# A change to a kernel

A Trainium2 kernel in Tile. Each change is traced through the code before it is run; then its result is given, and at the end why.

## The inputs

From the reference program:

~~~python
D_MODEL = 2048
BATCH = 1
SEQ = 256
DEPTH = 2
N_MIXERS = 2
HEAD_DIM = 128
EPS = 1e-6
FOX_HEADS = D_MODEL // HEAD_DIM
FOX_BLOCK = 128
DIL_PATTERNS = ((128, 1), (512, 4), (2048, 16))
N_GROUPS = len(DIL_PATTERNS)
DIL_SPAN = 128
DIL_HEADS = D_MODEL // (2 * HEAD_DIM)
DIL_V_DIM = D_MODEL // DIL_HEADS
ALIBI_MAX_EXP = 8.0
D_FF = 4 * D_MODEL
N_FOX_LAYERS = (DEPTH + 1) // 2
N_DIL_LAYERS = DEPTH // 2
kernel_name = "fox_dilated_hybrid_trunk"
_drawn_inputs = setup_inputs
def setup_inputs(seed: int = 0) -> dict:
    key = jax.random.key(seed)
    ks = jax.random.split(key, 16)
    D = D_MODEL
    nrm = lambda k, shape, fan_in: jax.random.normal(k, shape, jnp.float32) * fan_in ** -0.5
    x = jax.random.normal(ks[0], (BATCH, SEQ, D), jnp.float32)
    fox_qkv = nrm(ks[1], (N_FOX_LAYERS, D, 3 * FOX_HEADS * HEAD_DIM), D)
    fox_fg = 0.1 * nrm(ks[2], (N_FOX_LAYERS, D, FOX_HEADS), D)
    fox_w_in = jnp.concatenate([fox_qkv, fox_fg], axis=-1)
    fox_b_f = 3.0 + 0.1 * jax.random.normal(ks[3], (N_FOX_LAYERS, FOX_HEADS), jnp.float32)
    fox_q_gain = 1.0 + 0.02 * jax.random.normal(ks[4], (N_FOX_LAYERS, HEAD_DIM), jnp.float32)
    fox_k_gain = 1.0 + 0.02 * jax.random.normal(ks[5], (N_FOX_LAYERS, HEAD_DIM), jnp.float32)
    fox_w_out = nrm(ks[6], (N_FOX_LAYERS, FOX_HEADS * HEAD_DIM, D), FOX_HEADS * HEAD_DIM)
    dil_cols = 2 * N_GROUPS * DIL_HEADS * HEAD_DIM + DIL_HEADS * DIL_V_DIM
    dil_w_in = nrm(ks[7], (N_DIL_LAYERS, D, dil_cols), D)
    dil_q_gain = 1.0 + 0.02 * jax.random.normal(ks[8], (N_DIL_LAYERS, N_GROUPS, HEAD_DIM), jnp.float32)
    dil_k_gain = 1.0 + 0.02 * jax.random.normal(ks[9], (N_DIL_LAYERS, N_GROUPS, HEAD_DIM), jnp.float32)
    dil_w_out = nrm(ks[10], (N_DIL_LAYERS, DIL_HEADS * DIL_V_DIM, D), DIL_HEADS * DIL_V_DIM)
    mix_norm_g = 1.0 + 0.02 * jax.random.normal(ks[11], (DEPTH, D), jnp.float32)
    mlp_norm_g = 1.0 + 0.02 * jax.random.normal(ks[12], (DEPTH, D), jnp.float32)
    mlp_w_up = nrm(ks[13], (DEPTH, D, D_FF), D)
    mlp_w_down = nrm(ks[14], (DEPTH, D_FF, D), D_FF)
    return {"x": x, "fox_w_in": fox_w_in, "fox_b_f": fox_b_f, "fox_q_gain": fox_q_gain,
            "fox_k_gain": fox_k_gain, "fox_w_out": fox_w_out, "dil_w_in": dil_w_in,
            "dil_q_gain": dil_q_gain, "dil_k_gain": dil_k_gain, "dil_w_out": dil_w_out,
            "mix_norm_g": mix_norm_g, "mlp_norm_g": mlp_norm_g,
            "mlp_w_up": mlp_w_up, "mlp_w_down": mlp_w_down}
def setup_inputs(seed=0):
    import zlib
    import numpy as np
    out = dict(_drawn_inputs(seed))
    spreads = {}
    factors = {'fox_b_f': 23.272,
     'fox_q_gain': 8.0,
     'fox_k_gain': 8.0,
     'dil_q_gain': 8.0,
     'dil_k_gain': 8.0,
     'mix_norm_g': 4.687}
    for name, (base, spread) in spreads.items():
        noise = np.random.default_rng([zlib.crc32(name.encode()), seed]).standard_normal(out[name].shape)
        drawn = base * np.exp(spread * noise) if base else spread * noise
        out[name] = __import__('jax').numpy.asarray(drawn.astype(out[name].dtype))
    for name, factor in factors.items():
        out[name] = (out[name] * factor).astype(out[name].dtype)
    return out
~~~

## The kernel

This version passes the check below.

~~~python
import math
from contextlib import ExitStack
import concourse.bass as bass
import concourse.tile as tile
from concourse import mybir
from concourse.masks import make_identity
from concourse._compat import with_exitstack
F32 = mybir.dt.float32
F32R = mybir.dt.float32r
I32 = mybir.dt.int32
AF = mybir.ActivationFunctionType
ALU = mybir.AluOpType
AX = mybir.AxisListType
PSUM = bass.MemoryType.PSUM
P = 128
D = 2048
S = 256
NT = S // P
NC = 512
NX = D // NC
KC = D // P
DFF = 4 * D
FH = 16
DH = 8
EPS = 1e-6
BIG = 1e30
SCALE = 128.0 ** -0.5
DILATION = (1, 4, 16)
SPAN = 128
N_SLOPES = 3 * DH
RAW_BUFS = 5
W_BUFS = 5
W_SUB = 2
RAW_SUB = 2
CUT = 12
S_BUFS = 5
class Jobs:
    def __init__(self):
        self.now = 0
        self.live = []
        self.done = set()
        self.running = False
    def spawn(self, gen):
        self.live.append([self.now, None, gen])
        if not self.running:
            self._run()
    def _run(self):
        self.running = True
        for job in list(self.live):
            while job[0] <= self.now and (job[1] is None or job[1] in self.done):
                try:
                    got = next(job[2])
                except StopIteration:
                    self.live.remove(job)
                    break
                if isinstance(got, int):
                    job[0], job[1] = self.now + got, None
                    if not got:
                        continue
                else:
                    job[1] = got
        self.running = False
    def tick(self):
        self.now += 1
        self._run()
    def need(self, key):
        tries = 0
        while key not in self.done:
            self.tick()
            tries += 1
            assert tries < 10000, key
@with_exitstack
def trunk(ctx: ExitStack, tc, x, fox_w_in, fox_b_f, fox_q_gain, fox_k_gain, fox_w_out, dil_w_in,
          dil_q_gain, dil_k_gain, dil_w_out, mix_norm_g, mlp_norm_g, mlp_w_up, mlp_w_down, out):
    nc = tc.nc
    jobs = Jobs()
    const = ctx.enter_context(tc.tile_pool(name="const", bufs=1))
    act = ctx.enter_context(tc.tile_pool(name="act", bufs=1))
    wpool = ctx.enter_context(tc.tile_pool(name="wpool", bufs=1))
    work = ctx.enter_context(tc.tile_pool(name="work", bufs=1))
    small = ctx.enter_context(tc.tile_pool(name="small", bufs=8))
    dram = ctx.enter_context(tc.tile_pool(name="dram", bufs=1, space=bass.MemoryType.DRAM))
    ps_acc = ctx.enter_context(tc.tile_pool(name="ps_acc", bufs=4, space=PSUM))
    ps_tp = ctx.enter_context(tc.tile_pool(name="ps_tp", bufs=2, space=PSUM))
    ps_sc = ctx.enter_context(tc.tile_pool(name="ps_sc", bufs=2, space=PSUM))
    warm = small.tile([P, 1], F32, tag="warm", name="warm", bufs=1)
    nc.gpsimd.memset(warm, 0.0)
    nc.scalar.activation(warm, warm, AF.Exp)
    ident = const.tile([P, P], F32, name="ident")
    make_identity(nc, ident)
    mhalf = const.tile([P, 8], F32, name="mhalf")
    nc.gpsimd.memset(mhalf, -0.5)
    spare = ps_sc.tile([P, P], F32, tag="sc", name="spare")
    def wake(times):
        for _ in range(times):
            nc.tensor.transpose(spare, ident, ident)
    wake(8)
    gain = const.tile([P, 4 * KC + 8], F32, name="gain")
    MLP_G, FOX_G, DIL_G = 2 * KC, 4 * KC, 4 * KC + 2
    def gain_rows(name, sources, queue=nc.sync):
        rows = work.tile([2 * KC, P], F32, tag="s", name=name, bufs=S_BUFS)
        at = 0
        for src in sources:
            queue.dma_start(rows[at:at + src.shape[0], :], src)
            at += src.shape[0]
        return rows[0:at, :]
    def gain_columns(name, rows, at):
        n = rows.shape[0]
        ps = ps_tp.tile([P, 512], F32, tag="tp", name=f"ps_{name}")
        nc.tensor.transpose(ps[:, :n], rows, ident[:n, :n])
        return nc.vector.tensor_copy(gain[:, at:at + n], ps[:, :n])
    per_chunk = "l (c p) -> (l c) p"
    mix_rows = gain_rows("g_mix", [mix_norm_g.rearrange(per_chunk, p=P)], nc.gpsimd)
    xt = [act.tile([P, NT, NC], F32, tag=f"x{n}", name=f"x{n}") for n in range(NX)]
    xv = x[0].rearrange("(t p) d -> p t d", p=P)
    bf = const.tile([P, FH], F32, name="bf")
    wfs = work.tile([P, KC, 2 * FH], F32R, tag="t1", name="wfs")
    tables = {}
    def distances():
        di = work.tile([P, 3 * P], I32, tag="s", name="di", bufs=S_BUFS)
        nc.gpsimd.iota(di[:, 0:P], pattern=[[-1, P]], base=0, channel_multiplier=1)
        nc.gpsimd.iota(di[:, P:3 * P], pattern=[[-1, 2 * P]], base=P, channel_multiplier=1)
        return di
    def more_constants():
        yield 9
        wf = work.tile([P, KC, FH], F32, tag="t2", name="wf")
        with behind(issued["load"]):
            nc.sync.dma_start(wf, fox_w_in[0][:, 3 * D:3 * D + FH].rearrange("(c p) n -> p c n", p=P))
            nc.sync.dma_start(bf, fox_b_f.to_broadcast([P, FH]))
            qk_rows = gain_rows("g_qk", [fox_q_gain, fox_k_gain, dil_q_gain[0], dil_k_gain[0]])
            mlp_rows = gain_rows("g_mlp", [mlp_norm_g.rearrange(per_chunk, p=P)])
        di = distances()
        yield 6
        with behind(*issued["n0"]):
            nc.scalar.copy(wfs[:, :, 0:FH], wf)
            nc.vector.tensor_sub(wfs[:, :, FH:2 * FH], wf, wfs[:, :, 0:FH].bitcast(F32))
        jobs.done.add("wf")
        yield 1
        gain_columns("g_qk", qk_rows, FOX_G)
        for c in (FOX_G, DIL_G, DIL_G + 1, DIL_G + 2):
            nc.vector.tensor_scalar_mul(gain[:, c:c + 1], gain[:, c:c + 1], SCALE)
        yield 1
        gain_columns("g_mlp", mlp_rows, MLP_G)
        yield 1
        mask = work.tile([P, 3 * P], F32, tag="t0", name="mask")
        nc.vector.tensor_copy(mask, di)
        nc.vector.tensor_scalar(mask, mask, 0.0, None, ALU.is_ge)
        nc.vector.tensor_scalar(mask, mask, BIG, -BIG, ALU.mult, ALU.add)
        tables["mask"] = mask
        jobs.done.add("mask")
    def dilation_tables():
        di = distances()
        yield 2
        df = work.tile([P, 3 * P], F32, tag="s", name="df", bufs=S_BUFS)
        nc.vector.tensor_copy(df, di)
        for g, r in enumerate(DILATION):
            t = work.tile([P, 3 * P], F32, tag=f"t{g}", name=f"dist{g}")
            ok = work.tile([P, 3 * P], F32, tag="s", name=f"ok{g}", bufs=S_BUFS)
            nc.vector.tensor_scalar(ok, df, 0.0, None, ALU.is_ge)
            nc.vector.tensor_scalar(t, df, float(SPAN * r), None, ALU.is_le)
            nc.vector.tensor_mul(ok, ok, t)
            yield 1
            if r > 1:
                ri = work.tile([P, 3 * P], I32, tag="s", name=f"ri{g}", bufs=S_BUFS)
                nc.vector.tensor_scalar(ri, di, r - 1, None, ALU.bitwise_and)
                nc.vector.tensor_copy(t, ri)
                nc.vector.tensor_scalar(t, t, 0.0, None, ALU.is_equal)
                nc.vector.tensor_mul(ok, ok, t)
                yield 1
            nc.vector.tensor_mul(t, df, ok)
            nc.vector.tensor_scalar(ok, ok, -BIG, BIG, ALU.mult, ALU.add)
            nc.vector.tensor_add(t, t, ok)
            tables[g] = t
            jobs.done.add(("table", g))
            yield 1
    plan = []
    def add(w, rows, cols):
        for r in range(rows[0], rows[1], RAW_SUB * P):
            plan.append((w, r, cols))
    def add_pair(*chunks):
        for rows in ((0, CUT * P), (CUT * P, D)):
            for w, cols in chunks:
                add(w, rows, cols)
    def add_out(w):
        add_pair(*((w, [(n * NC, NC)]) for n in range(2)))
        for n in range(2, NX):
            add(w, (0, D), [(n * NC, NC)])
    for j in range(4):
        for part in range(3):
            add(fox_w_in[0], (0, D), [(part * D + j * NC, NC)])
    add_out(fox_w_out[0])
    def add_mlp(l):
        for b in range(4):
            if b == 0:
                add_pair(*((mlp_w_up[l], [(n * NC, NC)]) for n in range(2)))
            for n in range(0 if b else 2, 4):
                add(mlp_w_up[l], (0, D), [(b * D + n * NC, NC)])
            for n in range(NX):
                add(mlp_w_down[l], (b * D, (b + 1) * D), [(n * NC, NC)])
    add_mlp(0)
    for q4 in range(4):
        heads = [[(c, 2 * P), (3 * DH * P + c, 2 * P)] for c in (g * DH * P + q4 * 2 * P for g in range(3))]
        value = [(6 * DH * P + q4 * NC, NC)]
        if q4 == 0:
            add_pair((dil_w_in[0], value), (dil_w_in[0], heads[0]))
        for cols in heads[1:] if q4 == 0 else heads + [value]:
            add(dil_w_in[0], (0, D), cols)
    add_out(dil_w_out[0])
    add_mlp(1)
    issued = {}
    def behind(*instructions):
        stack = ExitStack()
        for i in instructions:
            stack.enter_context(tc.issue_after(getattr(i, "ins", i)))
        return stack
    def move(dst, src):
        with behind(issued["load"]):
            return nc.sync.dma_start(dst, src)
    def hold(first):
        if "held" not in issued:
            return ExitStack()
        with behind(issued["gained"]):
            nc.vector.memset(first, 0.0)
        return behind(*([issued["load"]] if issued["held"] == [] else []))
    state = {"raw": 0, "split": 0}
    raws, splits = [], []
    def load():
        i = state["raw"]
        if i >= len(plan):
            return
        w, r, cols = plan[i]
        t = wpool.tile([P, RAW_SUB, NC], F32, tag="raw", name=f"raw{i}", bufs=RAW_BUFS)
        at = 0
        for c, width in cols:
            src = w[r:r + RAW_SUB * P, c:c + width].rearrange("(c p) n -> p c n", p=P)
            if i:
                with hold(t[:, 0, 0:1]):
                    issued["load"] = nc.sync.dma_start(t[:, :, at:at + width], src)
            else:
                for part, queue in enumerate((nc.sync, nc.scalar)):
                    queue.dma_start(t[:, part, at:at + width], src[:, part, :])
            at += width
        raws.append(t)
        state["raw"] += 1
    def split():
        i = state["split"]
        per = RAW_SUB // W_SUB
        if i >= len(plan) * per:
            return
        raw = raws[i // per][:, (i % per) * W_SUB:(i % per + 1) * W_SUB, :]
        hi = wpool.tile([P, W_SUB, NC], F32R, tag="wh", name=f"wh{i}", bufs=W_BUFS)
        lo = wpool.tile([P, W_SUB, NC], F32R, tag="wl", name=f"wl{i}", bufs=W_BUFS)
        with behind(*([issued["gained"]] if i == 0 else issued.get("n0", []) if i < 2 * W_BUFS else [])):
            for part in ([slice(0, 1), slice(1, 2)] if i < 1 else [slice(0, W_SUB)]):
                issued["cast"] = nc.scalar.copy(hi[:, part, :], raw[:, part, :])
                issued["cut"] = nc.vector.tensor_sub(lo[:, part, :], raw[:, part, :], hi[:, part, :].bitcast(F32))
        splits.append((hi, lo))
        state["split"] += 1
        if state["raw"] == (i + 1) // per + RAW_BUFS - 1:
            load()
    def in_turn(w, apart=NC // 2):
        return w.rearrange("p (b h n) -> p b n h", n=apart, h=2)
    def by_column(acc, apart=NC // 2):
        return acc.rearrange("p (b n h) -> p b h n", n=apart, h=2)
    def halves(t, apart=NC // 2):
        return t.rearrange("p (b h n) -> p b h n", n=apart, h=2)
    used = [0]
    def sums():
        return [ps_acc.tile([P, NC], F32, tag="acc", name=f"acc{used[0]}_{t}") for t in range(NT)]
    def product_steps(acc, keys, lhs, steps):
        for k in steps:
            jobs.need(keys(k))
            i = k % W_SUB
            hi, lo = (in_turn(w[:, i, :]) for w in splits[used[0]])
            ah, al = lhs(k)
            for t in range(NT):
                tok = slice(t * P, (t + 1) * P)
                first, last = k == 0, k == KC - 1
                nc.tensor.matmul(acc[t], ah[:, tok], hi, start=first, stop=False)
                nc.tensor.matmul(acc[t], ah[:, tok], lo, start=False, stop=False)
                issued["product"] = nc.tensor.matmul(acc[t], al[:, tok], hi, start=False, stop=last)
            if i == W_SUB - 1:
                used[0] += 1
                split()
            jobs.tick()
    def product(keys, lhs, post):
        acc = sums()
        product_steps(acc, keys, lhs, range(KC))
        jobs.spawn(post(acc))
    def in_pair(new, steps, posts):
        banks = []
        for n in range(2):
            banks.append(new(n))
            steps(banks[n], range(CUT))
        for n in range(2):
            steps(banks[n], range(CUT, KC))
            jobs.spawn(posts[n](banks[n]))
    def last_product(keys, lhs, ready):
        parts = [(0, slice(0, NC)), (1, slice(0, S)), (1, slice(S, NC))]
        acc = [ps_acc.tile([P, NC], F32, tag="acc", name=f"last{x}") for x in range(len(parts))]
        begin = used[0]
        steps = [(k, x) for k in range(KC // 2) for x in range(len(parts))]
        steps += [(k, x) for x in range(len(parts)) for k in range(KC // 2, KC)]
        for k, x in steps:
            jobs.need(keys(k))
            t, cols = parts[x]
            hi, lo = (in_turn(w[:, k % W_SUB, :])[:, 0, cols.start // 2:cols.stop // 2, :]
                      for w in splits[begin + k // W_SUB])
            ah, al = lhs(k)
            tok = slice(t * P, (t + 1) * P)
            first, last = k == 0, k == KC - 1
            to = acc[x][:, 0:cols.stop - cols.start]
            nc.tensor.matmul(to, ah[:, tok], hi, start=first, stop=False)
            nc.tensor.matmul(to, ah[:, tok], lo, start=False, stop=False)
            nc.tensor.matmul(to, al[:, tok], hi, start=False, stop=last)
            if last:
                ready(to, t, cols)
            if k < KC // 2 and x == len(parts) - 1:
                if k % W_SUB == W_SUB - 1:
                    split()
                jobs.tick()
    def transposed_steps(banks, keys, both, steps):
        for k in steps:
            jobs.need(keys(k))
            i = k % W_SUB
            hi, lo = splits[used[0]]
            tokens = both(k)
            for b in range(NC // P):
                col = slice(b * P, (b + 1) * P)
                def main(first, last):
                    issued["product"] = nc.tensor.matmul(
                        banks[b], hi[:, i, col], in_turn(tokens.rearrange("p x s -> p (x s)"), P // 2), start=first, stop=last)
                def rest():
                    nc.tensor.matmul(banks[b][:, 0:S], lo[:, i, col], in_turn(tokens[:, 0, :], P // 2), start=False, stop=False)
                if k == 0:
                    main(True, False)
                    rest()
                else:
                    rest()
                    main(False, k == KC - 1)
            if i == W_SUB - 1:
                used[0] += 1
                split()
            jobs.tick()
    hT = {}
    rstd = {}
    def norm_begin(tag):
        rstd[tag] = small.tile([P, NT], F32, tag="rstd", name=f"rstd_{tag}", bufs=2)
        hT[tag] = [None] * (KC // 2)
        return small.tile([P, NT, NX], F32, tag="ssp", name=f"ssp_{tag}", bufs=2)
    def transposed_by_dma(tag, col, n):
        tiles = []
        for t in range(NT):
            tile_ = work.tile([P, NC], F32, tag="w", name=f"turned_{tag}_{n}_{t}", bufs=5)
            blocks = dram.tile([4, 32, 4, P], F32, tag="blocks", name=f"blocks_{tag}_{n}_{t}", bufs=4)
            nc.vector.transpose(tile_.rearrange("p (j b r) -> p b j r", j=4, b=4),
                                xt[n][:, t, :].rearrange("p (b j c) -> p b j c", j=4, c=32))
            for i in range(4):
                move(blocks[:, :, i, :].rearrange("j c x -> c j x"),
                     tile_[32 * i:32 * i + 32].rearrange("p (j x) -> p j x", j=4))
            tiles.append((tile_, blocks))
        yield 3
        for tile_, blocks in tiles:
            move(tile_, blocks.rearrange("j c i x -> (j c) (i x)"))
        yield 6
        for half in range(2):
            pr = n * 2 + half
            both = act.tile([P, 2, 2, S], F32R, tag="hT", name=f"hT_{tag}_{pr}", bufs=KC // 2)
            for i in range(2):
                gc = gain[:, col + pr * 2 + i:col + pr * 2 + i + 1]
                for t in range(NT):
                    src = tiles[t][0].rearrange("p (i b r) -> p b i r", i=4, b=4)[:, half * 2 + i]
                    hi, lo = (both[:, i, x, t * P:(t + 1) * P].rearrange("p (i r) -> p i r", i=4) for x in range(2))
                    with behind(issued["cast"]):
                        on_act = nc.scalar.activation(hi, src, AF.Copy, scale=gc)
                    with behind(issued["cut"]):
                        on_dve = nc.vector.scalar_tensor_tensor(lo, src, gc, hi.bitcast(F32), ALU.mult, ALU.subtract)
            issued[tag, pr] = issued[tag] = on_act, on_dve
            hT[tag][pr] = both
            jobs.done.add((tag, pr))
            yield 1
    def norm_chain(tag, col, n, ssp, wait, later):
        yield wait
        if tag != "n0":
            yield from transposed_by_dma(tag, col, n)
        else:
            for half in range(2):
                pr = n * 2 + half
                pt = ps_tp.tile([P, 2, S], F32, tag="tp", name=f"ptx_{tag}_{pr}")
                with behind(*([issued["product"]] if "product" in issued else [])):
                    for i in range(2):
                        for t in range(NT):
                            c = (half * 2 + i) * P
                            issued["transposed"] = nc.tensor.transpose(
                                pt[:, i, t * P:(t + 1) * P], xt[n][:, t, c:c + P], ident)
                both = act.tile([P, 2, 2, S], F32R, tag="hT", name=f"hT_{tag}_{pr}", bufs=KC // 2)
                for i in range(2):
                    gc = gain[:, col + pr * 2 + i:col + pr * 2 + i + 1]
                    on_act = nc.scalar.activation(both[:, i, 0, :], pt[:, i, :], AF.Copy, scale=gc)
                    on_dve = nc.vector.scalar_tensor_tensor(both[:, i, 1, :], pt[:, i, :], gc,
                                                            both[:, i, 0, :].bitcast(F32), ALU.mult, ALU.subtract)
                issued[tag, pr] = issued[tag] = on_act, on_dve
                hT[tag][pr] = both
                jobs.done.add((tag, pr))
                yield 1
        yield later
        with behind(issued["cast"]):
            for t in range(NT):
                junk = work.tile([P, NC], F32, tag="w", name=f"junk_{tag}_{n}_{t}", bufs=5)
                nc.scalar.activation(junk, xt[n][:, t, :], AF.Square, accum_out=ssp[:, t, n:n + 1])
        jobs.done.add((tag, "n", n))
        if n == NX - 1:
            for m in range(NX):
                yield (tag, "n", m)
            ms = small.tile([P, NT], F32, tag="ms", name=f"ms_{tag}", bufs=2)
            rstd[tag, 2] = small.tile([P, NT], F32, tag="rstd2", name=f"rstd2_{tag}", bufs=2)
            nc.vector.tensor_reduce(ms, ssp, AX.X, ALU.add)
            nc.vector.tensor_scalar(ms, ms, 1.0 / D, EPS, ALU.mult, ALU.add)
            nc.gpsimd.tensor_tensor(rstd[tag], ms, mhalf[:, :NT], ALU.pow)
            nc.vector.tensor_mul(rstd[tag, 2], rstd[tag], rstd[tag])
            jobs.done.add((tag, "rstd"))
    def lhs_h(tag):
        def get(k):
            both = hT[tag][k // 2]
            return both[:, k % 2, 0, :], both[:, k % 2, 1, :]
        return get
    def keys_h(tag):
        return lambda k: (tag, k // 2)
    def qk_chain(acc, tag, key, parts):
        yield (tag, "rstd")
        sq = []
        for t in range(NT):
            s = work.tile([P, NC], F32, tag="w", name=f"sq_{key}_{t}", bufs=5)
            nc.scalar.activation(halves(s), by_column(acc[t]), AF.Square, scale=rstd[tag][:, t:t + 1])
            sq.append(s)
        ss = small.tile([P, NT, 4], F32, tag="ss", name=f"ss_{key}")
        for t in range(NT):
            nc.vector.tensor_reduce(ss[:, t, :], sq[t].rearrange("p (h d) -> p h d", h=4), AX.X, ALU.add)
        nc.vector.tensor_scalar(ss, ss, 1.0 / P, EPS, ALU.mult, ALU.add)
        rq = small.tile([P, NT, 4], F32, tag="rq", name=f"rq_{key}")
        nc.gpsimd.tensor_tensor(rq, ss, mhalf.rearrange("p (t h) -> p t h", t=NT), ALU.pow)
        yield 3
        qn = []
        for t in range(NT):
            nc.vector.tensor_scalar_mul(rq[:, t, :], rq[:, t, :], rstd[tag][:, t:t + 1])
            q = work.tile([P, 4, P], F32, tag="w", name=f"qn_{key}_{t}", bufs=5)
            nc.vector.tensor_mul(q.rearrange("p (h g) d -> p h g d", h=2),
                                 acc[t].rearrange("p (g d h) -> p h g d", h=2, g=2),
                                 rq[:, t, :].rearrange("p (h g) -> p h g", h=2).unsqueeze(3).to_broadcast([P, 2, 2, P]))
            qn.append(q)
        turns = []
        for t in range(NT):
            turned = sq[t].rearrange("p (j h r) -> p j h r", j=4, h=4)
            nc.vector.transpose(turned.rearrange("p j h r -> p h j r"),
                                qn[t].rearrange("p h (j c) -> p h j c", c=32))
            blocks = dram.tile([4, 32, 4, P], F32, tag="blocks", name=f"blocks_{key}_{t}", bufs=4)
            for i in range(4):
                move(blocks[:, :, i, :].rearrange("j c x -> c j x"), sq[t][32 * i:32 * i + 32].rearrange("p (j x) -> p j x", j=4))
            turns.append(blocks)
        yield 4
        for t in range(NT):
            move(qn[t], turns[t].rearrange("j c i x -> (j c) (i x)").rearrange("p (h d) -> p h d", h=4))
        yield 7
        for t in range(NT):
            yield 2
            for n, (c, nh, gcol, (whole, hi, lo)) in enumerate(parts):
                keys = hi.shape[2] == S
                src = qn[t].rearrange("p i (h r) -> p h i r", h=4)[:, c // P:c // P + nh]
                to = sq[0].rearrange("p (n i x) -> p n i x", n=2, i=2)[:, n] if t else whole
                with behind(issued["cast"]):
                    nc.scalar.activation(to.rearrange("p h (i r) -> p h i r", i=4), src, AF.Copy, scale=gain[:, gcol:gcol + 1])
                if t == 0 and not keys:
                    continue
                at = slice(t * P, (t + 1) * P) if keys else slice(0, P)
                a, b = (x[:, :, at].rearrange("p i (h n) -> p i h n", h=2) for x in (hi, lo))
                of = to.rearrange("p i (n h) -> p i h n" if keys else "p i (h n) -> p i h n", h=2)
                nc.scalar.copy(a, of)
                with behind(issued["cut"]):
                    nc.vector.tensor_sub(b, of, a.bitcast(F32))
        jobs.done.add(key)
    def v_chain(acc, tag, key, dst):
        yield (tag, "rstd")
        whole, v_hi, v_lo = dst
        by_rstd = [rstd[tag][:, t:t + 1] for t in range(NT)]
        nc.scalar.activation(halves(v_hi), by_column(acc[0]), AF.Copy, scale=by_rstd[0])
        nc.vector.scalar_tensor_tensor(halves(v_lo), by_column(acc[0]), by_rstd[0], halves(v_hi).bitcast(F32),
                                       ALU.mult, ALU.subtract)
        nc.scalar.activation(halves(whole), by_column(acc[1]), AF.Copy, scale=by_rstd[1])
        jobs.done.add(key)
        yield 0
    oT = {}
    def by_token(po):
        return po[:, 0:S].rearrange("p (n b) -> p b n", b=2)
    def pv(pt_sb, vt, cols, o_hi, o_lo, name):
        for i, c in enumerate(cols):
            if i:
                yield 1
            po = ps_sc.tile([P, 512], F32, tag="sc", name=f"po_{name}_{i}")
            whole, v_hi, v_lo = vt
            p_hi, p_lo, p_whole = pt_sb
            with behind(issued["product"]):
                for v, p, first in ((v_hi, p_hi, True), (v_hi, p_lo, False), (v_lo, p_hi, False)):
                    nc.tensor.matmul(po[:, 0:S], v[:, c:c + P], p.rearrange("p (b n) -> p n b", b=2), start=first, stop=False)
                nc.tensor.matmul(by_token(po)[:, 1], whole[:, c:c + P], p_whole, start=False, stop=True)
            hi, lo = (o.rearrange("p (b n) -> p b n", b=2) for o in (o_hi[i], o_lo[i]))
            nc.scalar.copy(hi, by_token(po))
            nc.vector.tensor_sub(lo, by_token(po), hi.bitcast(F32))
    def p_turned(p, name):
        turned = work.tile([P, 4, 3, 32], F32, tag="s", name=f"turned_{name}", bufs=S_BUFS)
        nc.vector.transpose(turned.rearrange("p j b r -> p b j r"), p.rearrange("p (b j c) -> p b j c", b=3, c=32))
        blocks = dram.tile([4, 32, 4, 3 * 32], F32, tag="pblocks", name=f"pblocks_{name}", bufs=4)
        for i in range(4):
            move(blocks[:, :, i, :].rearrange("j c x -> c j x"),
                 turned[32 * i:32 * i + 32].rearrange("p j b r -> p j (b r)"))
        yield 4
        move(turned.rearrange("p i b r -> p (i b r)"), blocks.rearrange("j c i x -> (j c) (i x)"))
        yield 5
        return turned
    def p_split(turned, name):
        p_hi, p_lo = (work.tile([P, S], F32R, tag=f"pT{x}", name=f"pT{x}_{name}", bufs=2) for x in "hl")
        first = turned.rearrange("p i b r -> p b i r")[:, 0:2]
        hi, lo = (x.rearrange("p (b i r) -> p b i r", b=2, i=4) for x in (p_hi, p_lo))
        with behind(issued["cast"]):
            nc.scalar.copy(hi, first)
        with behind(issued["cut"]):
            nc.vector.tensor_sub(lo, first, hi.bitcast(F32))
        return p_hi, p_lo, turned[:, :, 2, :]
    def p_transposed(p, name):
        pt = ps_tp.tile([P, 3 * P], F32, tag="tp", name=f"ptp_{name}")
        for b in range(3):
            nc.tensor.transpose(pt[:, b * P:(b + 1) * P], p[:, b * P:(b + 1) * P], ident)
        p_hi, p_lo = (work.tile([P, S], F32R, tag=f"pT{x}", name=f"pT{x}_{name}", bufs=2) for x in "hl")
        p_whole = work.tile([P, P], F32, tag="s", name=f"pTw_{name}", bufs=S_BUFS)
        nc.scalar.copy(p_hi, pt[:, 0:S])
        nc.vector.tensor_sub(p_lo, pt[:, 0:S], p_hi.bitcast(F32))
        nc.scalar.copy(p_whole, pt[:, S:3 * P])
        return p_hi, p_lo, p_whole
    def heads_pair(name, slot, keys):
        whole = work.tile([P, 2, P], F32, tag=f"qkw{slot}", name=f"{name}w", bufs=1)
        hi, lo = (work.tile([P, 2, S if keys else P], F32R, tag=f"{'k' if keys else 'q'}{x}{slot}",
                            name=f"{name}{x}", bufs=1) for x in "hl")
        return whole, hi, lo
    def values(name):
        whole = work.tile([P, NC], F32, tag="vw", name=f"{name}w", bufs=1)
        v_hi, v_lo = (work.tile([P, NC], F32R, tag=f"v{x}", name=f"{name}{x}", bufs=1) for x in "hl")
        return whole, v_hi, v_lo
    def scores(ps, t, q, k, i):
        (q_whole, q_hi, q_lo), (k_whole, k_hi, k_lo) = q, k
        if t == 0:
            nc.tensor.matmul(ps[:, 0:P], q_whole[:, i, :], k_whole[:, i, :], start=True, stop=True)
            return
        for x, (a, b) in enumerate(((q_hi, k_hi), (q_hi, k_lo), (q_lo, k_hi))):
            nc.tensor.matmul(ps[:, P:3 * P], a[:, i, :], in_turn(b[:, i, :], P // 2), start=x == 0, stop=x == 2)
    c_q = const.tile([P, NT, FH], F32, name="c_q")
    negc = dram.tile([FH, 3 * P], F32, tag="negc", name="negc", bufs=1)
    def gate(tag):
        pf = ps_sc.tile([2 * FH, S], F32, tag="sc", name="pf")
        for k in range(KC):
            for x, h in enumerate(lhs_h(tag)(k)):
                nc.tensor.matmul(pf, wfs[:, k, :], h, start=k + x == 0, stop=k + x == KC)
        jobs.spawn(gate_chain(tag, pf))
    def gate_chain(tag, pf):
        yield (tag, "rstd")
        tri = work.tile([P, P], F32, tag="s", name="tri", bufs=S_BUFS)
        nc.gpsimd.memset(tri, 1.0)
        nc.gpsimd.affine_select(out=tri, in_=tri, compare_op=ALU.is_ge, fill=0.0, base=0,
                                pattern=[[1, P]], channel_multiplier=-1)
        ones = work.tile([P, P], F32, tag="s", name="ones", bufs=S_BUFS)
        nc.gpsimd.memset(ones, 1.0)
        f = work.tile([2 * FH, S], F32, tag="s", name="g_f", bufs=S_BUFS)
        nc.vector.tensor_copy(f, pf)
        yield 3
        pft = ps_sc.tile([P, NT, 2 * FH], F32, tag="sc", name="pft")
        for t in range(NT):
            nc.tensor.transpose(pft[:, t, :], f[:, t * P:(t + 1) * P], ident[:2 * FH, :2 * FH])
        z = small.tile([P, NT, FH], F32, tag="g_z", name="g_z", bufs=1)
        for t in range(NT):
            r = rstd[tag][:, t:t + 1]
            nc.vector.scalar_tensor_tensor(z[:, t, :], pft[:, t, 0:FH], r, bf, ALU.mult, ALU.add)
            nc.vector.scalar_tensor_tensor(z[:, t, :], pft[:, t, FH:2 * FH], r, z[:, t, :], ALU.mult, ALU.add)
        neg = small.tile([P, NT, FH], F32, tag="g_n", name="g_n", bufs=1)
        nc.vector.tensor_scalar(neg, z, -1.0, None, ALU.mult)
        nc.vector.tensor_tensor(neg, neg, z, ALU.min)
        e = small.tile([P, NT, FH], F32, tag="g_e", name="g_e", bufs=1)
        nc.scalar.activation(e, neg, AF.Exp)
        yield 1
        u = small.tile([P, NT, FH], F32, tag="g_u", name="g_u", bufs=1)
        nc.vector.tensor_scalar(u, e, 2.0, None, ALU.add)
        nc.vector.reciprocal(u, u)
        nc.vector.tensor_mul(u, e, u)
        u2 = small.tile([P, NT, FH], F32, tag="g_u2", name="g_u2", bufs=1)
        nc.vector.tensor_mul(u2, u, u)
        s = small.tile([P, NT, FH], F32, tag="g_s", name="g_s", bufs=1)
        nc.vector.tensor_scalar(s, u2, 1.0 / 19.0, None, ALU.mult)
        for odd in (17, 15, 13, 11, 9, 7, 5, 3):
            nc.vector.scalar_tensor_tensor(s, s, 1.0 / odd, u2, ALU.add, ALU.mult)
        nc.vector.scalar_tensor_tensor(s, s, 1.0, u, ALU.add, ALU.mult)
        nc.vector.tensor_scalar(z, z, 0.0, None, ALU.min)
        lf = small.tile([P, NT, FH], F32, tag="g_lf", name="g_lf", bufs=1)
        nc.vector.scalar_tensor_tensor(lf, s, -2.0, z, ALU.mult, ALU.add)
        yield 10
        pc = ps_sc.tile([P, NT, FH], F32, tag="sc", name="pc")
        nc.tensor.matmul(pc[:, 0, :], tri, lf[:, 0, :], start=True, stop=True)
        nc.tensor.matmul(pc[:, 1, :], ones, lf[:, 0, :], start=True, stop=False)
        nc.tensor.matmul(pc[:, 1, :], tri, lf[:, 1, :], start=False, stop=True)
        nc.vector.tensor_copy(c_q, pc)
        yield 1
        pct = ps_sc.tile([FH, S], F32, tag="sc", name="pct")
        for t in range(NT):
            nc.tensor.transpose(pct[:, t * P:(t + 1) * P], c_q[:, t, :], ident)
        ct = work.tile([FH, 3 * P], F32, tag="s", name="g_ct", bufs=S_BUFS)
        nc.vector.tensor_scalar(ct[:, P:], pct, -1.0, None, ALU.mult)
        nc.vector.tensor_copy(ct[:, 0:P], ct[:, P:2 * P])
        move(negc, ct)
        jobs.done.add("gate")
    def fox_head(j, hh, qT, kT, vt):
        h = 4 * j + hh
        at = ((0, 2, 4, 7) if j == 3 else (0, 4, 8, 12))[hh] + 2
        yield ("fq", j)
        yield "gate"
        yield "mask"
        if hh:
            yield ("fk", j)
            yield at - 4
        bias = work.tile([P, 3 * P], F32, tag="bias", name=f"bias{h}", bufs=2)
        move(bias, negc[h:h + 1, :].to_broadcast([P, 3 * P]))
        yield 4
        nc.vector.tensor_add(bias, bias, tables["mask"])
        if hh == 0:
            yield ("fk", j)
            yield 2
        ps = ps_sc.tile([P, 512], F32, tag="sc", name=f"sc_f{h}")
        with behind(issued["product"]):
            for t in range(NT):
                scores(ps, t, qT[hh // 2], kT[hh // 2], hh % 2)
        s = work.tile([P, 3 * P], F32, tag="s", name=f"s_f{h}", bufs=S_BUFS)
        nm = small.tile([P, NT], F32, tag="nm", name=f"nm_f{h}")
        den = small.tile([P, NT], F32, tag="den", name=f"den_f{h}")
        spans = [slice(0, P), slice(P, 3 * P)]
        for t in range(NT):
            nc.vector.scalar_tensor_tensor(s[:, spans[t]], ps[:, spans[t]], c_q[:, t, h:h + 1],
                                           bias[:, spans[t]], ALU.add, ALU.add)
        for t in range(NT):
            nc.vector.tensor_reduce(nm[:, t:t + 1], s[:, spans[t]], AX.X, ALU.max, negate=True)
        yield 1
        for t in range(NT):
            nc.scalar.activation(s[:, spans[t]], s[:, spans[t]], AF.Exp, bias=nm[:, t:t + 1],
                                 accum_out=den[:, t:t + 1])
        yield 1
        nc.vector.reciprocal(den, den)
        for t in range(NT):
            nc.vector.tensor_scalar_mul(s[:, spans[t]], s[:, spans[t]], den[:, t:t + 1])
        if j == 3 and hh > 1:
            yield 2
            pt_sb = p_transposed(s, f"f{h}")
            yield 1
        else:
            turned = yield from p_turned(s, f"f{h}")
            yield ("fv", j)
            pt_sb = p_split(turned, f"f{h}")
        yield 3
        if ("f", h // 2) not in oT:
            oT["f", h // 2] = tuple(
                act.tile([P, 2, S], F32R, tag=f"aT{x}", name=f"oTf{x}_{h}", bufs=KC // 2) for x in "hl")
        hi, lo = oT["f", h // 2]
        yield from pv(pt_sb, vt, [hh * P], [hi[:, h % 2, :]], [lo[:, h % 2, :]], f"f{h}")
        jobs.done.add(("of", h))
    def dil_head(q4, i, qTs, kTs, vt):
        h = 2 * q4 + i
        for g in range(3):
            yield ("dqk", q4, g)
        yield (3 if q4 == 3 else 6) * i + 2
        s = work.tile([P, 3, 3 * P], F32, tag="sd", name=f"sd{h}", bufs=1)
        for g in range(3):
            yield ("table", g)
            ps = ps_sc.tile([P, 512], F32, tag="sc", name=f"sc_d{h}_{g}")
            with behind(issued["product"]):
                for t in range(NT):
                    scores(ps, t, qTs[g], kTs[g], i)
            slope = 2.0 ** (-8.0 * (g * DH + h + 1) / N_SLOPES)
            nc.vector.scalar_tensor_tensor(s[:, g, :], tables[g], -slope, ps[:, 0:3 * P], ALU.mult, ALU.add)
            yield 1
        nm = small.tile([P, NT], F32, tag="nm", name=f"nm_d{h}")
        den = small.tile([P, NT], F32, tag="den", name=f"den_d{h}")
        spans = [slice(0, P), slice(P, 3 * P)]
        for t in range(NT):
            nc.vector.tensor_reduce(nm[:, t:t + 1], s[:, :, spans[t]], AX.XY, ALU.max, negate=True)
        yield 1
        for t in range(NT):
            nc.scalar.activation(s[:, :, spans[t]], s[:, :, spans[t]], AF.Exp, bias=nm[:, t:t + 1],
                                 accum_out=den[:, t:t + 1])
        yield 1
        nc.vector.reciprocal(den, den)
        p = work.tile([P, 3 * P], F32, tag="s", name=f"p_d{h}", bufs=S_BUFS)
        nc.vector.tensor_add(p, s[:, 0, :], s[:, 1, :])
        nc.vector.tensor_add(p, p, s[:, 2, :])
        for t in range(NT):
            nc.vector.tensor_scalar_mul(p[:, spans[t]], p[:, spans[t]], den[:, t:t + 1])
        if (q4, i) == (3, 1):
            yield 2
            pt_sb = p_transposed(p, f"d{h}")
        else:
            turned = yield from p_turned(p, f"d{h}")
            yield ("dv", q4)
            pt_sb = p_split(turned, f"d{h}")
        yield 3
        hi, lo = (act.tile([P, 2, S], F32R, tag=f"aT{x}", name=f"oTd{x}_{h}", bufs=KC // 2) for x in "hl")
        oT["d", h] = hi, lo
        yield from pv(pt_sb, vt, [i * S, i * S + P], [hi[:, 0, :], hi[:, 1, :]], [lo[:, 0, :], lo[:, 1, :]], f"d{h}")
        jobs.done.add(("od", h))
    def dilated(tag):
        for q4 in range(4):
            qTs = [heads_pair(f"dqT{q4}_{g}", g, False) for g in range(3)]
            kTs = [heads_pair(f"dkT{q4}_{g}", 3 + g, True) for g in range(3)]
            vt = values(f"dv{q4}")
            def heads_post(g):
                return lambda acc: qk_chain(acc, tag, ("dqk", q4, g),
                                            [(0, 2, DIL_G + g, qTs[g]), (2 * P, 2, DIL_G + 3 + g, kTs[g])])
            def value_post(acc):
                return v_chain(acc, tag, ("dv", q4), vt)
            if q4 == 0:
                in_pair(lambda n: sums(), lambda acc, ks: product_steps(acc, keys_h(tag), lhs_h(tag), ks),
                        [value_post, heads_post(0)])
            for g in range(1 if q4 == 0 else 0, 3):
                product(keys_h(tag), lhs_h(tag), heads_post(g))
            for i in range(2):
                jobs.spawn(dil_head(q4, i, qTs, kTs, vt))
            if q4:
                product(keys_h(tag), lhs_h(tag), value_post)
    def add_chain(acc, n, then, ready, scale):
        yield scale and (scale, "rstd") or 0
        for t in range(NT):
            at = halves(xt[n][:, t, :])
            if scale:
                nc.vector.scalar_tensor_tensor(at, by_column(acc[t]), rstd[scale, 2][:, t:t + 1], at, ALU.mult, ALU.add)
            else:
                nc.vector.tensor_add(at, at, by_column(acc[t]))
            if ready is not None:
                ready(n, t)
        if then is not None:
            jobs.spawn(then(n))
        yield 0
    def final_add(n, tag):
        def ready(acc, t, cols):
            at = halves(xt[n][:, t, :])[:, 0, :, cols.start // 2:cols.stop // 2]
            sums = acc.rearrange("p (n h) -> p h n", h=2)
            nc.vector.scalar_tensor_tensor(at, sums, rstd[tag, 2][:, t:t + 1], at, ALU.mult, ALU.add)
            dst = out[0][t * P:(t + 1) * P, n * NC:(n + 1) * NC].rearrange("p (h n) -> p h n", h=2)
            (nc.scalar if cols.start else nc.sync).dma_start(dst[:, :, cols.start // 2:cols.stop // 2], at)
        return ready
    def out_proj(keys, lhs, then=None, ready=None, scale=None, pair=False):
        posts = [lambda acc, n=n: add_chain(acc, n, then, ready, scale) for n in range(NX)]
        if pair:
            in_pair(lambda n: sums(), lambda acc, ks: product_steps(acc, keys, lhs, ks), posts)
        for n in range(2 if pair else 0, NX):
            if ready is not None and n == NX - 1:
                last_product(keys, lhs, final_add(n, scale))
            else:
                product(keys, lhs, posts[n])
    def store(n, t):
        nc.sync.dma_start(out[0][t * P:(t + 1) * P, n * NC:(n + 1) * NC], xt[n][:, t, :])
    def up_chain(banks, key, n, aT):
        yield 0
        z = []
        for half in range(2):
            t = work.tile([P, 2, S], F32, tag="w", name=f"z_{key}_{n}_{half}", bufs=5)
            for i in range(2):
                bank = banks[half * 2 + i]
                at = halves(t[:, i, :], P // 2)
                nc.scalar.copy(at, by_column(bank[:, S:2 * S], P // 2))
                nc.vector.tensor_add(at, by_column(bank[:, 0:S], P // 2), at)
            z.append(t)
        for half in range(2):
            pr = n * 2 + half
            a = z[half]
            nc.vector.scalar_tensor_tensor(a, a, 0.0, a, ALU.max, ALU.mult)
            hi = act.tile([P, 2, S], F32R, tag="aTh", name=f"aTh_{key}_{pr}", bufs=KC // 2)
            lo = act.tile([P, 2, S], F32R, tag="aTl", name=f"aTl_{key}_{pr}", bufs=KC // 2)
            nc.scalar.copy(hi, a)
            nc.vector.tensor_sub(lo, a, hi.bitcast(F32))
            aT[pr] = (hi, lo)
            jobs.done.add((key, pr))
            yield 1
    def up_banks(key, n):
        other = (ps_sc, "sc") if n % 2 == 0 else (ps_tp, "tp")
        pools = (other, (ps_acc, "acc"))
        return [pool.tile([P, NC], F32, tag=tag, name=f"up_{key}_{n}_{tag}{i}") for pool, tag in pools for i in range(2)]
    def mlp(tag, **after):
        for b in range(4):
            key = f"{tag}a{b}"
            aT = {}
            posts = [lambda banks, n=n: up_chain(banks, key, n, aT) for n in range(4)]
            def steps(banks, ks):
                transposed_steps(banks, keys_h(tag), lambda k: hT[tag][k // 2][:, k % 2], ks)
            if b == 0:
                in_pair(lambda n: up_banks(key, n), steps, posts)
            for n in range(0 if b else 2, 4):
                banks = up_banks(key, n)
                steps(banks, range(KC))
                jobs.spawn(posts[n](banks))
            out_proj(lambda k: (key, k // 2),
                     lambda k: (aT[k // 2][0][:, k % 2, :], aT[k // 2][1][:, k % 2, :]),
                     scale=tag, **(after if b == 3 else {}))
    def normed(tag, col, wait=lambda n: 2, later=lambda n: 2):
        ssp = norm_begin(tag)
        return lambda n: norm_chain(tag, col, n, ssp, wait(n), later(n))
    first = normed("n0", 0, lambda n: (0, 2, 6, 10)[n], lambda n: (13, 11, 9, 7)[n])
    def load_x(n):
        for t in range(NT) if n == 0 else [slice(0, NT)]:
            with hold(xt[n][:, 0, 0:1]):
                queue = nc.scalar if t == 1 else nc.sync
                issued["load"] = queue.dma_start(xt[n][:, t, :], xv[:, t, n * NC:(n + 1) * NC])
    def rest():
        while state["split"] - used[0] < W_BUFS:
            split()
            yield 1
    load_x(0)
    load()
    gained = gain_columns("g_mix", mix_rows, 0)
    issued["gained"] = gained
    issued["held"] = True
    for what in (load, lambda: load_x(1), load, lambda: load_x(2), load, lambda: load_x(3), load):
        what()
        issued["held"] = []
    del issued["held"]
    jobs.spawn(first(0))
    with behind(issued["transposed"]):
        wake(3)
    split()
    for n in range(1, NX):
        jobs.spawn(first(n))
    jobs.spawn(rest())
    jobs.spawn(more_constants())
    tag = "n0"
    for j in range(4):
        qT = [heads_pair(f"fqT{j}_{i}", i, False) for i in range(2)]
        kT = [heads_pair(f"fkT{j}_{i}", 3 + i, True) for i in range(2)]
        vt = values(f"fv{j}")
        product(keys_h(tag), lhs_h(tag), lambda acc: qk_chain(
            acc, tag, ("fq", j), [(0, 2, FOX_G, qT[0]), (2 * P, 2, FOX_G, qT[1])]))
        if j == 0:
            jobs.need("wf")
            gate(tag)
        product(keys_h(tag), lhs_h(tag), lambda acc: qk_chain(
            acc, tag, ("fk", j), [(0, 2, FOX_G + 1, kT[0]), (2 * P, 2, FOX_G + 1, kT[1])]))
        for hh in range(4):
            jobs.spawn(fox_head(j, hh, qT, kT, vt))
        product(keys_h(tag), lhs_h(tag), lambda acc: v_chain(acc, tag, ("fv", j), vt))
    out_proj(lambda k: ("of", k),
             lambda k: (oT["f", k // 2][0][:, k % 2, :], oT["f", k // 2][1][:, k % 2, :]),
             normed("n1", MLP_G), pair=True)
    jobs.spawn(dilation_tables())
    mlp("n1", then=normed("n2", KC))
    dilated("n2")
    out_proj(lambda k: ("od", k // 2),
             lambda k: (oT["d", k // 2][0][:, k % 2, :], oT["d", k // 2][1][:, k % 2, :]),
             normed("n3", MLP_G + KC), pair=True)
    mlp("n3", ready=store)
    while jobs.live:
        jobs.tick()
_INS = ["x", "fox_w_in", "fox_b_f", "fox_q_gain", "fox_k_gain", "fox_w_out", "dil_w_in", "dil_q_gain",
        "dil_k_gain", "dil_w_out", "mix_norm_g", "mlp_norm_g", "mlp_w_up", "mlp_w_down"]
_OUTS = [((1, 256, 2048), "float32")]
def kernel(**inputs):
    import numpy as _np
    import concourse.bacc as _bacc
    import concourse.tile as _tile
    from concourse import mybir as _mybir
    from concourse.bass_utils import run_bass_kernel_spmd as _run
    nc = _bacc.Bacc("TRN2", target_bir_lowering=False, num_devices=1)
    arrays, args = {}, []
    for name in _INS:
        a = _np.ascontiguousarray(inputs[name])
        arrays[f"in_{name}_dram"] = a
        args.append(nc.dram_tensor(f"in_{name}_dram", a.shape, _mybir.dt.from_np(a.dtype), kind="ExternalInput").ap())
    for i, (shape, dtype) in enumerate(_OUTS):
        dt = _mybir.dt.from_np(_np.dtype(dtype))
        args.append(nc.dram_tensor(f"out_{i}_dram", shape, dt, kind="ExternalOutput").ap())
    with _tile.TileContext(nc) as tc:
        trunk(tc, *args)
    r = _run(nc, [arrays], core_ids=[0])
    got = tuple(r.results[0][f"out_{i}_dram"] for i in range(len(_OUTS)))
    return got[0]
~~~

## The check

Each version is built for the chip and then run in the instruction-level simulator with its race detector on. The run must end, and the outputs must be finite and agree with the reference within bounds. A version can fail by a data race, a semaphore race, a deadlock, NaN or inf, wrong values, a read of memory that it has not written, or a refusal by the build. The simulator fills memory that was never written with NaN and refuses most reads of bytes that still belong to an earlier tile. Tile gives a tile its slot at its first write; tiles of one tag take their slots in the order in which the code first writes them, while other ready work may be reordered; a deadlock over slots is found when the kernel is built. The race detector takes semaphore waits and drains, with what follows from them, as order. Queue order serves between TensorE's matmuls and transposes, except in the row-tile case below; on another engine it does not order a compute instruction's write after an earlier compute instruction's read, whatever the distance. It also counts as data races, when nothing orders them, two engines on one PSUM bank and 32-partition quadrant, reads included; two matmuls from different row tiles of one tiling mode into one bank and quadrant; and two Pool instructions in which different Q7 cores both read or both write the same 16 partitions, the cores being counted from each operand's start partition. A wait on an engine's compute instruction covers its earlier compute instructions. Most reads of SBUF or PSUM bytes last written under another tensor's name are refused, padding included.

## Change 1, to the kernel above

~~~diff
--- before.py
+++ after.py
@@ -40,6 +40,7 @@
         self.live = []
         self.done = set()
         self.running = False
+        self.each_step = lambda: None
     def spawn(self, gen):
         self.live.append([self.now, None, gen])
         if not self.running:
@@ -63,6 +64,7 @@
     def tick(self):
         self.now += 1
         self._run()
+        self.each_step()
     def need(self, key):
         tries = 0
         while key not in self.done:
@@ -74,6 +76,23 @@
           dil_q_gain, dil_k_gain, dil_w_out, mix_norm_g, mlp_norm_g, mlp_w_up, mlp_w_down, out):
     nc = tc.nc
     jobs = Jobs()
+    pinned = {"last": None}
+    def pin():
+        traced = nc.cur_bb.bb.instructions
+        at = len(traced)
+        while at and traced[at - 1] is not pinned["last"]:
+            at -= 1
+        if pinned["last"] is None:
+            at = len(traced)
+        for i in traced[at:]:
+            before = pinned.get(i.engine)
+            if before is not None:
+                tc.add_manual_dep(
+                    i, before.name,
+                    mybir.DependencyInfo(mybir.DependencyClass.NoSync, mybir.DependencyReason.DATA),
+                    reason="in the order of the trace")
+            pinned[i.engine] = i
+        pinned["last"] = traced[-1]
     const = ctx.enter_context(tc.tile_pool(name="const", bufs=1))
     act = ctx.enter_context(tc.tile_pool(name="act", bufs=1))
     wpool = ctx.enter_context(tc.tile_pool(name="wpool", bufs=1))
@@ -833,6 +852,8 @@
     jobs.spawn(more_constants())
     tag = "n0"
     for j in range(4):
+        if j == 0:
+            jobs.each_step = lambda: jobs.now >= 24 and pin()
         qT = [heads_pair(f"fqT{j}_{i}", i, False) for i in range(2)]
         kT = [heads_pair(f"fkT{j}_{i}", 3 + i, True) for i in range(2)]
         vt = values(f"fv{j}")
~~~

### Trace

1. The hunks, in order.
 - `Jobs.__init__` gains a do-nothing `each_step`.
 - `tick` calls `each_step` after `_run`.
 - `pin()` takes the instructions traced since the last call. It gives each a NoSync edge to the previous traced instruction on the same `i.engine`, through `tc.add_manual_dep(i, before.name, ...)`.
 - The loop at `j == 0` sets `each_step` to call `pin` from `jobs.now >= 24` to the end of the kernel.
 - No tile, shape, tag, index, bank or semaphore is altered. Only the freedom to reorder within PE, ACT, DVE, Pool and SP changes.

2. Which instructions does `pin` cover? The first call finds `pinned["last"] is None`, sets `at = len(traced)`, adds nothing and records the last instruction. Each later call walks back to that instruction. The walk relies on `is` identity of list entries. How the builder hands out that list is not printed, so nothing is rested on it. As written, each engine's trace from tick 25 to the last tick becomes one chain.

3. Could the edges contradict the existing ones? `issue_after` always names an already traced instruction (`issued["load"]`, `"cast"`, `"cut"`, `"product"`). Data edges also point backwards in the trace. The new edges do too, so the explicit edges alone form no cycle.

4. What remains is slots. A tile gets its slot at its first write, and a release waits for all accessors of the old tile. If a first write is traced before the old tile's last access, the passing kernel can run that access first. With the chain it cannot do so when both sit on one engine. The tags therefore need counting in ticks, with products of 16 ticks.

5. Tag `w`, 5 slots, j = 0. The fq chain starts at 19 (rstd), `qn` is written at 22, and its t = 0 and t = 1 parts come at 35 and 37. The fk chain starts at 32 and writes `qn` at 35. At 35, after the older job's t = 0 part, the old `sq[0]`, the old `qn[1]`, two new `sq` and the new `qn[0]` fill 5 slots. The new `qn[1]` is a DVE write needing a sixth. Does that lock? The old `qn[1]` is last read by the ACT activation at 37. ACT at ticks 35 to 37 needs only the returned DMA data and weight slots with earlier readers. ACT gets there, the slot frees, and DVE goes on.

6. For j = 1 to 3 the fq and fk chains start 16 apart. At T+16 the older one holds `sq[0]` and `qn[1]`, so two new `sq` fit. At T+19 it has finished. Tag `w` closes there.

7. Fox heads, relative to 48j, j < 3. Scores come at 52, 56, 60, 64 and `pv` at 66, 70, 74, 78. Tag `s` holds at most 5 tiles. `bias` (2 slots) is read by the earlier head before the later one writes, because `_run` walks `live` in spawn order. The single-slot v tiles are rewritten at 96, after 78.

8. Fox heads at j = 3. Scores come at 52, 54, 56, 59. Head 14 writes `pTh` at 60 and runs `pv` at 64. Head 12 writes at 63 and runs `pv` at 66. Head 15 writes at 63, a third tile for 2 slots. ACT blocks there until PE runs head 14's `pv`. PE has that queued behind product steps whose weights were split about ten ticks earlier, with a free `sc` slot, so it gets there. Head 13 writes at 65 and waits in the same way for head 12's `pv` at 66. There is no cycle.

9. MLP. Each `up_chain` reads all its banks at its spawn tick. `z` frees within one tick. `aTh`/`aTl` are rewritten only after the preceding down products are traced. `hT` of the next norm begins after the last up product. These close.

10. Dilated heads, tag `sd`: `s = work.tile([P, 3, 3 * P], F32, tag="sd", name=f"sd{h}", bufs=1)`. Its first write is `nc.vector.scalar_tensor_tensor(s[:, g, :], ...)`, on DVE. From first score tick t, the g loop takes t, t+1, t+2. The max reduces are at t+3 and Exp at t+4. At t+5 come `nc.vector.tensor_add(p, s[:, 0, :], s[:, 1, :])` and `nc.vector.tensor_add(p, p, s[:, 2, :])`, the last readers.

11. When does head i = 1 start? By `yield (3 if q4 == 3 else 6) * i + 2`. For q4 = 0, counted from the start of `dilated`, the last `dqk` is done at 82. Head 0 runs from 84 and last reads at 89; head 1 first writes at 90. For q4 = 1 the ticks are 132, 137 and 138. The single slot is free in both cases, and q4 = 2 repeats that spacing.

12. For q4 = 3 the last `dqk` is done at 192 + 66 = 258. Head 6 starts at 260: scores 260, 261, 262, reduces 263, Exp 264, adds 265. Head 7 starts at 258 + 5 = 263. Both waited on the same key, so the gap is 3 whatever the absolute tick. At 263 the trace holds head 6's DVE reduces, then head 7's DVE write of `sd7`, and only at 265 head 6's DVE adds of `sd6`.

13. Does anything let that through, as in steps 5 and 8? `sd7` needs the only `sd` slot, still held by `sd6`. Its release needs the two `tensor_add` reads, which are on DVE itself. The `pin` edges make every DVE instruction after the `sd7` write wait for it, these adds included. So the `sd7` write waits for the release of `sd6`, the release waits for the adds, and the adds wait for the `sd7` write. That is a cycle on every schedule. Without the pins, DVE could run head 6's adds while the `sd7` write stayed pending.

14. The rest, briefly. The rest of the output projection and the last MLP come after this point. The added edges remove no waits, so no race or changed value arises from them.

15. Weighing. The tight places on `w` and `pTh` resolve because another engine does the freeing. The `sd` slot at q4 = 3 does not, since writer and last readers are both pinned on DVE in the wrong order. The forecast is a deadlock over slots, found while the kernel is built.

Verdict before the run: it deadlocks (chance of passing: 4 in 100).

### Result

The version deadlocked.

~~~text
DeadlockException: Deadlock detected!
Tile raw525_13155 (needed by I-13156, InstDMACopy from kernel.py::257) is waiting for a slot of tag 'raw' of pool 'wpool' (bufs=5); all of that tag's slots are held by raw520_13018, raw521_13036, raw522_13065, raw523_13089, raw524_13120.
Tile sd7_13138 (needed by I-13144, InstTensorScalarPtr from kernel.py::700) is waiting for a slot of tag 'sd' of pool 'work' (bufs=1); all of that tag's slots are held by sd6_13091.
Tile sc_d7_2_13184 (needed by I-13185, InstMatmult from kernel.py::569) is waiting for a slot of tag 'sc' of pool 'ps_sc' (bufs=2); all of that tag's slots are held by sc_d7_0_13139, sc_d7_1_13159.
Tile wh521_13196 (needed by I-13198, InstTensorCopy from kernel.py::274) is waiting for a slot of tag 'wh' of pool 'wpool' (bufs=5); all of that tag's slots are held by wh516_13032, wh517_13061, wh518_13085, wh519_13116, wh520_13151.
If the tiles on a line above must be live at the same time, raise bufs= for their tag or give some of them another tag.
  line 900, in kernel: with _tile.TileContext(nc) as tc:
~~~

## Trying a fix

Steps 12 and 13 found it. The message confirms them: sd7_13138, first written by I-13144, waits for the one slot of tag 'sd', held by sd6_13091. Head 7 needs the gap of 6 that the other quarters use; the raw, sc and wh lines likely follow from the blocked write.

~~~diff
--- before.py
+++ after.py
@@ -689,5 +689,5 @@
         for g in range(3):
             yield ("dqk", q4, g)
-        yield (3 if q4 == 3 else 6) * i + 2
+        yield 6 * i + 2
         s = work.tile([P, 3, 3 * P], F32, tag="sd", name=f"sd{h}", bufs=1)
         for g in range(3):
~~~

Head 6 last reads sd6 at 265, and head 7 now first writes sd7 at 266, so the pinned DVE order frees the slot first. Head 7 finishes at 277, head 6 at 278; the output projection first needs them at 282 and 280. Tags s and pT stay within 5 and 2 slots, and no space is added. The norm and MLP that follow repeat patterns already scheduled; last_product, with 3 of 4 acc banks, is the less tested part. Chance of passing: 88 in 100.

The patched version passed the check.

The run confirms that the patched version builds and passes with the pins kept; it was not run on a chip. The patch cures the fault. "Head 7 needs the gap of 6" is too strong: with 5, the write falls in the tick of head 6's adds, and `_run` takes head 6 first. The closer start of the last head is given up.

## Why change 1 failed

The deciding rule is Tile's: a tile of a tag with `bufs=1` can take its slot only after the last access to the earlier tile. In the code, `pin` chains every DVE instruction traced between its first and its last call. A first write traced ahead of the old tile's last reads on DVE therefore waits for itself. Before the change the same spacing stood, but DVE instructions could be reordered, and head 6's adds could go ahead of head 7's write.

On a chip. The build stops while the instructions are being ordered, so no program exists and nothing reaches a chip.

The trace in hindsight. Steps 12 and 13 decided it, and both hold: the slot, its writer and its last readers meet on one pinned engine. Step 2 rested on the unprinted behaviour of the builder's instruction list; the deadlock shows that the edges took effect. Step 7 stated "at most 5 tiles" for tag `s` without a count. The message lists neither `w`, `pTh` nor `s`, and the patched version passed with the pins, which settles the doubts of steps 5 to 8.

To carry over. When a change pins an engine to trace order, check each tag for a first write traced before the old tile's last reader. If the write is on the pinned engine and every slot is held by a tile whose last access is traced later on that engine, the build deadlocks. If the last access is on another engine, follow what it and the other remaining accesses wait for: the build deadlocks only if one of these leads back to the write.
